# A change to a kernel

A Trainium2 kernel in Tile for eight cores. Each change is traced through the code before it is run; then its result is given, and at the end why.

## The inputs

From the reference program:

~~~python
D_MODEL = 1024
BATCH = 1
SEQ = 512
DEPTH = 2
MEM_LEN = 256
HEAD_DIM = 64
DA_HEADS = 4
DA_V_DIM = 2 * HEAD_DIM
GQ_HEADS = 8
GQ_KV_HEADS = 2
GQ_REP = GQ_HEADS // GQ_KV_HEADS
MX_HEADS = 4
MX_HEAD_DIM = 128
BRANCH_W = 512
N_BRANCHES = 3
GRID_W = 64
ROPE_THETA = 10000.0
Q_BLOCK = 128
NORM_EPS = 1e-6
N_GROUPS = 4
EXPERTS_PER_GROUP = 8
N_EXPERTS = N_GROUPS * EXPERTS_PER_GROUP
TOP_K = 2
D_EXPERT = 512
MOE_BLOCK = 128
IN_WIDTHS = (DA_HEADS * 2 * HEAD_DIM,
             DA_HEADS * 2 * HEAD_DIM,
             DA_HEADS * DA_V_DIM,
             GQ_HEADS * HEAD_DIM,
             GQ_KV_HEADS * HEAD_DIM,
             GQ_KV_HEADS * HEAD_DIM,
             MX_HEADS * MX_HEAD_DIM,
             N_BRANCHES * D_MODEL)
D_IN = sum(IN_WIDTHS)
kernel_name = 'hybrid_diffattn_axialgqa_memxattn_hiermoe'
F32 = jnp.float32
_drawn_inputs = setup_float32
def setup_float32(seed: int = 0) -> dict:
    key = jax.random.key(0)
    ks = jax.random.split(key, 32)
    def nrm(k, shape, scale):
        return jax.random.normal(k, shape, F32) * scale
    def gain(k, shape):
        return 1.0 + 0.02 * jax.random.normal(k, shape, F32)
    D = D_MODEL
    return {
        'x': nrm(ks[0], (BATCH, SEQ, D), 1.0),
        'mem': nrm(ks[1], (BATCH, MEM_LEN, D), 1.0),
        'mem_norm_g': gain(ks[2], (D,)),
        'w_mem_kv': nrm(ks[3], (D, 2 * MX_HEADS * MX_HEAD_DIM), D ** -0.5),
        'norm1_g': gain(ks[4], (DEPTH, D)),
        'w_in': nrm(ks[5], (DEPTH, D, D_IN), D ** -0.5),
        'lam_q1': nrm(ks[6], (DEPTH, HEAD_DIM), 0.1),
        'lam_k1': nrm(ks[7], (DEPTH, HEAD_DIM), 0.1),
        'lam_q2': nrm(ks[8], (DEPTH, HEAD_DIM), 0.1),
        'lam_k2': nrm(ks[9], (DEPTH, HEAD_DIM), 0.1),
        'subln_g': gain(ks[10], (DEPTH, DA_V_DIM)),
        'q_norm_g': gain(ks[11], (DEPTH, HEAD_DIM)),
        'k_norm_g': gain(ks[12], (DEPTH, HEAD_DIM)),
        'w_up_a': nrm(ks[13], (DEPTH, BRANCH_W, D), BRANCH_W ** -0.5),
        'w_up_b': nrm(ks[14], (DEPTH, BRANCH_W, D), BRANCH_W ** -0.5),
        'w_up_c': nrm(ks[15], (DEPTH, BRANCH_W, D), BRANCH_W ** -0.5),
        'w_out': nrm(ks[16], (DEPTH, D, D), D ** -0.5),
        'norm2_g': gain(ks[17], (DEPTH, D)),
        'w_router_group': nrm(ks[18], (DEPTH, D, N_GROUPS), D ** -0.5),
        'b_router_group': nrm(ks[19], (DEPTH, N_GROUPS), 0.01),
        'w_router_expert': nrm(ks[20], (DEPTH, D, N_EXPERTS), D ** -0.5),
        'b_router_expert': nrm(ks[21], (DEPTH, N_EXPERTS), 0.01),
        'w_exp_gate': nrm(ks[22], (DEPTH, N_EXPERTS, D, D_EXPERT), D ** -0.5),
        'w_exp_up': nrm(ks[23], (DEPTH, N_EXPERTS, D, D_EXPERT), D ** -0.5),
        'w_exp_down': nrm(ks[24], (DEPTH, N_EXPERTS, D_EXPERT, D), D_EXPERT ** -0.5),
        'final_norm_g': gain(ks[25], (D,)),
    }
def setup_float32(seed=0):
    import zlib
    import numpy as np
    out = dict(_drawn_inputs(seed))
    spreads = {}
    factors = {'mem_norm_g': 4.774,
     'q_norm_g': 5.048,
     'k_norm_g': 5.954,
     'b_router_group': 4.12,
     'b_router_expert': 3.202,
     'final_norm_g': 7.845,
     'lam_q2': 4.334,
     'subln_g': 2.837}
    for name, (base, spread) in spreads.items():
        noise = np.random.default_rng([zlib.crc32(name.encode()), seed]).standard_normal(out[name].shape)
        drawn = base * np.exp(spread * noise) if base else spread * noise
        out[name] = __import__('jax').numpy.asarray(drawn.astype(out[name].dtype))
    for name, factor in factors.items():
        out[name] = (out[name] * factor).astype(out[name].dtype)
    return out
def setup_inputs():
    return {k: jnp.asarray(v).astype(jnp.bfloat16) for k, v in setup_float32(0).items()}
~~~

## The kernel

This version passes the check below. Parts that the changes do not touch are left out, as marked.

~~~python
import math
import numpy as np
import concourse.bass as bass
import concourse.tile as tile
from concourse import mybir
F16 = mybir.dt.float16
BF = mybir.dt.bfloat16
F32 = mybir.dt.float32
I32 = mybir.dt.int32
AF = mybir.ActivationFunctionType
ALU = mybir.AluOpType
AX = mybir.AxisListType
ET = mybir.EngineType
RG = [list(range(8))]
EPS = 1e-6
ALL = (ET.Pool, ET.Activation, ET.PE, ET.DVE, ET.SP)
def input_shard_spec():
    return {"x": (None, ("core_a", "core_b", "hbm"), None)}
def _tables():
    tok = 4 * np.arange(128)[:, None] + np.arange(4)[None, :]
    inv1 = 10000.0 ** (-np.arange(0, 64, 2) / 64.0)
    a1 = tok[:, :, None] * inv1
    inv2 = 10000.0 ** (-np.arange(0, 32, 2) / 32.0)
    a2 = np.concatenate([(tok // 64)[:, :, None] * inv2, (tok % 64)[:, :, None] * inv2], -1)
    def blocks(a):
        c, s = np.cos(a), np.sin(a)
        return np.stack([np.concatenate([c, c], -1), np.concatenate([-s, s], -1)], 1)
    return np.ascontiguousarray(np.stack([blocks(a1), blocks(a2)])).astype(np.float16)
def kernel(tc, ins, outs):
    nc = tc.nc
    PE, V, A, G, SP = nc.tensor, nc.vector, nc.scalar, nc.gpsimd, nc.sync
    DEP = mybir.DependencyInfo(mybir.DependencyClass.Sync, mybir.DependencyReason.DATA)
    def after(a, b):
        tc.add_manual_dep(a.ins, b.ins.name, DEP, reason="gate")
# ... lines 35 to 66 left out
    small = np.ascontiguousarray(np.broadcast_to(np.tile(64.0 + 64.0 * np.arange(7), 4)[None, :], (128, 28))).astype(np.float16)
# ... lines 68 to 75 left out
    ):
        def ps32(name="ps", shape=(128, 512)):
            return psp.tile(list(shape), F32, name=name, tag="ps")
        def ps16(name="pt", shape=(128, 1024)):
            return psp.tile(list(shape), F16, name=name, tag="ps")
        def S(shape, dt, name, tag=None):
            return sb.tile(shape, dt, name=name, tag=tag or name)
        recent = []
        def load(out, in_, gate=None, deep=3):
            m = SP.dma_start(out=out, in_=in_)
            if gate is not None:
                after(m, gate)
            if len(recent) >= deep:
                after(m, recent[-deep])
            recent.append(m)
            return m
        xb = S([64, 1024], BF, "xb", "mp")
        SP.dma_start(out=xb[:], in_=ins["x"][0])
        c_a = cp.tile([128, 256], F16, name="c_a")
        SP.dma_start(out=c_a[:], in_=d_cst[:, 0:256])
        c_b = cp.tile([128, 512], F16, name="c_b")
# ... lines 97 to 101 left out
        mhalf = cp.tile([128, 8], F32, name="mhalf")
        V.memset(mhalf[:], -0.5)
        junk = cp.tile([128, 8], F16, name="junk")
        A.activation(out=junk[:], in_=mhalf[:], func=AF.Square)
        graw = [cp.tile([n, 128], BF, name=f"graw{i}") for i, n in enumerate((24, 18))]
        A.dma_start(out=graw[0][0:16, :], in_=ins["norm1_g"][:, :].rearrange("l (k p) -> (l k) p", p=128))
        A.dma_start(out=graw[0][16:24, :], in_=ins["mem_norm_g"][:].rearrange("(k p) -> k p", p=128))
        w4 = wp.tile([128, 8, 512], BF, name="w4")
        wg = wp.tile([128, 8, 384], BF, name="wg")
        wup = wp.tile([128, 12, 128], BF, name="wup")
        wo = wp.tile([128, 1024], BF, name="wo")
        xg_ = wp.tile([128, 4, 8, 512], BF, name="w_eg")
        xu_ = wp.tile([128, 4, 8, 512], BF, name="w_eu")
        xd_ = wp.tile([128, 4, 4, 1024], BF, name="w_ed")
        def w_in(l):
            return ins["w_in"][l].rearrange("(k p) c -> p k c", p=128)
        def load_qkv(l, half=None, gate=None, deep=3):
            for kh in (range(2) if half is None else (half,)):
                for lo, n, off in ((0, 128, sp_q), (128, 64, sp_ka), (192, 64, sp_kb), (256, 64, sp_va), (320, 64, sp_vb)):
                    load(w4[:, 4 * kh:4 * kh + 4, lo:lo + n], w_in(l)[:, 4 * kh:4 * kh + 4, bass.ds(off, n)], gate, deep)
        def load_cq(l, gate=None, deep=3):
            load(w4[:, :, 384:512], w_in(l)[:, :, bass.ds(sp_pair * 128 + 2304, 128)], gate, deep)
        def load_gates(l, gate=None):
            v = ins["w_in"][l].rearrange("(k p) c -> p k c", p=128)
            for b in (2, 0, 1):
                load(wg[:, :, 128 * b:128 * b + 128], v[:, :, bass.ds(sp_pid * 128 + 2816 + 1024 * b, 128)], gate)
        def load_mid(l, gate=None):
            for b, nm in enumerate(("w_up_a", "w_up_b", "w_up_c")):
                load(wup[:, 4 * b:4 * b + 4, :], ins[nm][l].rearrange("(f p) c -> p f c", p=128)[:, :, bass.ds(sp_pid * 128, 128)], gate)
            load(wo[:], ins["w_out"][l, bass.ds(sp_pid * 128, 128), :], gate)
        def expert_loads(l):
            for nms in (("w_exp_gate", "w_exp_up"), ("w_exp_down",)):
                for j in range(4):
                    for nm in nms:
                        dst = dict(w_exp_gate=xg_, w_exp_up=xu_, w_exp_down=xd_)[nm]
                        vw = ins[nm][l, bass.ds(sp_pid + 8 * j, 1)].rearrange("o (k p) c -> p (o k) c", p=128)
                        n = vw.shape[1] // 4
                        for h in range(4):
                            yield dst[:, j, n * h:n * h + n, :], vw[:, n * h:n * h + n, :]
        queues = [expert_loads(l) for l in range(2)]
        def load_exp(l, n, gate=None):
            for _ in range(n):
                nxt = next(queues[l], None)
                if nxt:
                    load(nxt[0], nxt[1], gate, 5)
        memb = xd_[:, 3, 0:2, :]
        wmk = xd_[:, 3, 2:4, :].rearrange("p a (b c) -> p (a b) c", c=256)
        tyt = cp.tile([128, 16], F32, name="tyt")
        tR = cp.tile([128, 2, 4, 64], F16, name="tR")
        gqk = cp.tile([128, 2, 2, 64], BF, name="gqk")
# ... lines 152 to 155 left out
        brow = cp.tile([64, 2, 36], BF, name="brow")
        sml = cp.tile([128, 28], F16, name="sml")
        g2r = cp.tile([64, 1024], BF, name="g2r")
        def next_loads(gate):
            after(SP.dma_start(out=tyt[:], in_=d_ty[bass.ds(sp_gqa, 1)].rearrange("o p c -> p (o c)")), gate)
            SP.dma_start(out=tR[:], in_=d_rope[bass.ds(sp_gqa, 1)].rearrange("o p s t e -> p (o s) t e"))
            SP.dma_start(out=gqk[:, :, 0], in_=ins["q_norm_g"][:, :].partition_broadcast(128))
            SP.dma_start(out=gqk[:, :, 1], in_=ins["k_norm_g"][:, :].partition_broadcast(128))
            load_qkv(0, 1, None, 99)
# ... lines 165 to 179 left out
            SP.dma_start(out=brow[:, :, 0:4], in_=ins["b_router_group"][:, :].partition_broadcast(64))
            SP.dma_start(out=brow[:, :, 4:36], in_=ins["b_router_expert"][:, :].partition_broadcast(64))
            SP.dma_start(out=sml[:], in_=d_small[:, :])
            load_mid(0)
            SP.dma_start(out=g2r[:], in_=ins["norm2_g"][0].partition_broadcast(64))
            load_exp(0, 6)
        x16f = cp.tile([128, 1024], F16, name="x16")
        V.memset(x16f[64:128, :], 0.0)
        x16 = x16f[0:64, :]
        gcol = cp.tile([128, 42], F32, name="gcol")
        def gains(i):
            n = (24, 18)[i]
            ps = ps32("psg")
            PE.matmul(ps[:, 0:n], lhsT=graw[i][:], rhs=idn[0:n, 0:n], start=True, stop=True)
            V.tensor_copy(out=gcol[:, 24 * i:24 * i + n], in_=ps[:, 0:n])
        def warm(n):
            ps = ps32("psw")
            for i in range(2 * n):
                PE.matmul(ps[:, 256 * (i % 2):256 * (i % 2) + 256], lhsT=idn, rhs=c_a[:], start=True, stop=True)
        def rstd_of(ss, n, cols, scale, nm):
            ms = S([n, cols], F32, "ms" + nm)
            V.tensor_scalar(out=ms[:], in0=ss, scalar1=scale, scalar2=EPS, op0=ALU.mult, op1=ALU.add)
            r = S([n, cols], F32, "rs" + nm)
            G.tensor_tensor(out=r[:], in0=ms[:], in1=mhalf[0:n, 0:cols], op=ALU.pow)
            return r
        def x_squares(srcs, flip=False):
            ss = S([64, 2], F32, "ss")
            st = S([64, 1], F32, "st")
            sq = [S([64, 512], F16, f"sq{h}", ("sqh", "ptm_")[h]) for h in range(2)]
            first = 1 if flip else 0
            for h in (first, 1 - first):
                A.activation(out=sq[h][:], in_=srcs[h], func=AF.Square, scale=1.0 / 32, accum_out=ss[:, h:h + 1])
                if h == first:
                    V.tensor_scalar(out=st[:], in0=ss[:, h:h + 1], scalar1=EPS, scalar2=None, op0=ALU.add)
            return ss[:, 1 - first:2 - first], st
        def x_pow(ss):
            r = S([64, 1], F32, "rsx")
            ms = S([64, 1], F32, "msx")
            V.tensor_tensor(out=ms[:], in0=ss[0], in1=ss[1][:], op=ALU.add)
            mark["pow"] = G.tensor_tensor(out=r[:], in0=ms[:], in1=mhalf[0:64, 0:1], op=ALU.pow)
            return r
        gsub, wr, mco = {}, {}, {}
        tB = cp.tile([128, 2, 4, 4, 64], F16, name="tB")
        def prep_rope(l):
            if l == 0:
                V.tensor_scalar(out=gqk[:], in0=gqk[:], scalar1=tyt[:, 0:1], scalar2=tyt[:, 1:2], op0=ALU.mult, op1=ALU.add)
            t = tB
            for b in range(4):
                gv = gqk[:, l, b // 2]
                V.tensor_tensor(out=t[:, 0, :, b], in0=tR[:, 0], in1=gv.unsqueeze(1).to_broadcast([128, 4, 64]), op=ALU.mult)
                for h in range(2):
                    V.tensor_tensor(out=t[:, 1, :, b, 32 * h:32 * h + 32], in0=tR[:, 1, :, 32 * h:32 * h + 32],
                                    in1=gv[:, 32 - 32 * h:64 - 32 * h].unsqueeze(1).to_broadcast([128, 4, 32]), op=ALU.mult)
        def prep_lam():
            lp = S([128, 2, 2, 64], F32, "lp", "dgm")
            for i in range(2):
                G.tensor_tensor(out=lp[:, i], in0=lamv[:, 2 * i], in1=lamv[:, 2 * i + 1], op=ALU.mult)
            yield
            ls = cp.tile([128, 2, 2], F32, name="ls")
            V.reduce_sum(out=ls[:], in_=lp[:], axis=AX.X)
            A.activation(out=ls[:], in_=ls[:], func=AF.Exp)
            for l in range(2):
                yield
                li = 0.8 - 0.6 * math.exp(-0.3 * l)
                t = cp.tile([128, 1], F32, name=f"nlam{l}")
                V.tensor_tensor(out=t[:], in0=ls[:, 1, l:l + 1], in1=ls[:, 0, l:l + 1], op=ALU.subtract)
                V.tensor_scalar(out=t[:], in0=t[:], scalar1=-li, scalar2=None, op0=ALU.add)
                m = cp.tile([128, 4], F32, name=f"mco{l}")
                V.scalar_tensor_tensor(out=m[:], in0=tyt[:, 10:14], scalar=t[:], in1=tyt[:, 6:10], op0=ALU.mult, op1=ALU.add)
                mco[l] = m
                g_ = cp.tile([128, 1], F32, name=f"gsub{l}")
                V.tensor_scalar(out=g_[:], in0=gcol[:, 40 + l:41 + l], scalar1=1.0 - li, scalar2=tyt[:, 1:2], op0=ALU.mult, op1=ALU.mult)
                V.tensor_tensor(out=g_[:], in0=g_[:], in1=tyt[:, 0:1], op=ALU.add)
                gsub[l] = g_
            yield
        bias = cp.tile([64, 2, 36], F32, name="bias")
        def prep_router():
            for l in range(2):
                w_ = cp.tile([128, 8, 36], F16, name=f"wr{l}")
                V.tensor_copy(out=w_[:, :, 0:4], in_=wr_raw[:, l, 0:32].rearrange("p (k c) -> p k c", c=4))
                V.tensor_copy(out=w_[:, :, 4:36].rearrange("p k (c j) -> p k c j", j=4),
                              in_=wr_raw[:, l, 32:288].rearrange("p (k j c) -> p k c j", j=4, c=8))
                wr[l] = w_
            V.tensor_copy(out=bias[:, :, 0:4], in_=brow[:, :, 0:4])
            for l in range(2):
                V.tensor_copy(out=bias[:, l, 4:36].rearrange("p (c j) -> p c j", j=4),
                              in_=brow[:, l, 4:36].rearrange("p (j c) -> p c j", j=4))
        v_sb = cp.tile([128, 4, 129], F16, name="v_sb")
        V.memset(v_sb[:, :, 128:129], 1.0)
        mv_sb = cp.tile([128, 2, 128], F16, name="mv_sb")
        mkT = cp.tile([128, 256], F16, name="mkT")
        cq_ = cp.tile([128, 2, 6], F32, name="cumq")
        V.memset(cq_[:], 0.0)
        mhz = cp.tile([128, 1], F32, name="mhz")
        V.memset(mhz[:], 0.0)
        zero = cp.tile([128, 1], F16, name="zero")
        V.memset(zero[:], 0.0)
        sqr = cp.tile([128, 2, 3, 65], BF, name="sqr")
        V.memset(sqr[:, :, :, 64:65], EPS)
        qz = cp.tile([128, 2, 512], F16, name="qz")
        for i in range(2):
# ... lines 281 to 283 left out
        def h_send(l, get_r):
            hT = [S([128, 8, 64, 4], F16, f"hT{h}", f"hx{h}") for h in range(2)]
            rt = S([128, 4, 1], F32, "rt")
            with tc.collective(replica_groups=RG, shared_outs=[hT[0][:], hT[1][:], rt[:]], sems=3) as cc:
                srcs = get_r()
                if l:
                    V.tensor_copy(out=x16[:, 0:512], in_=srcs[0])
                    A.copy(out=x16[:, 512:1024], in_=srcs[1])
                    xs = x16
                else:
                    gains(0)
                    xs = xb[:]
                for h in range(2):
                    ps = ps32("psh", (128, 4, 64))
                    for k in range(4):
                        PE.matmul(ps[:, k], lhsT=xs[:, 512 * h + 128 * k:512 * h + 128 * k + 128], rhs=idn[0:64, 0:64], start=True, stop=True)
                    msg = S([128, 64, 4], F16, f"hmsg{h}", ("cqs", "om")[h])
                    m = V.tensor_tensor(out=msg[:], in0=ps[:].rearrange("p k t -> p t k"),
                                    in1=gcol[:, 8 * l + 4 * h:8 * l + 4 * h + 4].unsqueeze(1).to_broadcast([128, 64, 4]), op=ALU.mult)
                    cc.remote_dma_broadcast_einops(hT[h][:], msg[:], remote_sem=cc.sems[h], repeat="R p t k -> S p R t k")
                    if h and l == 0:
                        next_loads(m)
                ss = x_squares(srcs)
                r = x_pow(ss)
                if l:
                    load_cq(1, mark["pow"])
                    load_gates(1)
                cc.remote_dma_broadcast_einops(rt[:], r[:], remote_sem=cc.sems[2], repeat="R (u t) d -> S (R u) t d", sizes=dict(t=4, u=16))
                if l:
                    warm(9)
# ... lines 314 to 318 left out
                for h in range(2):
                    cc.wait_inc(cc.sems[h], 16, acquire=[hT[h][:]])
                cc.wait_inc(cc.sems[2], 16, acquire=[rt[:]])
            return [t[:].rearrange("p r (u t) k -> p t (r u) k", t=4) for t in hT], rt
        def mem_norm():
            ss = cp.tile([128, 2], F32, name="mss")
            sq = S([128, 1024], F16, "msq", "mp")
            A.activation(out=sq[:], in_=memb[:, 0], func=AF.Square, accum_out=ss[:, 0:1])
            sq = S([128, 1024], F16, "msq1", "t1")
            V.scalar_tensor_tensor(out=sq[:], in0=memb[:, 1], scalar=1.0, in1=memb[:, 1], op0=ALU.mult, op1=ALU.mult, accum_out=ss[:, 1:2])
            r = rstd_of(ss[:], 128, 2, 1.0 / 1024, "mem")
# ... lines 330 to 366 left out
        def attention(l, hT, rt):
            oT = [S([128, 8, 256], F16, f"oT{b}", ("xa0", "xa1", "oT2")[b]) for b in range(3)]
            rp = [S([128, 2, 1024], F16, f"rq{h}") for h in range(2)]
            with tc.collective(replica_groups=RG, shared_outs=[t[:] for t in oT + rp], sems=5) as cc:
                pss = attend(l, hT, rt, oT, rp, cc)
            return lambda: sum_finish(pss, rp, (((0, 1), (0, 1)), ((2, 3), (0, 1))))
        def attend(l, hT, rt, oT, rp, cc):
# ... lines 374 to 384 left out
            def proj_c(kh):
                for k in range(4):
                    PE.matmul(pc[:, 0:256], lhsT=w4[:, 4 * kh + k, 384:512], rhs=hT[kh][:, bass.ds(pe_hf * 2, 2), :, k],
                              start=(kh == 0 and k == 0), stop=(kh == 1 and k == 3))
# ... lines 389 to 414 left out
            def pows(js, cs):
                G.tensor_tensor(out=rr[:, js, cs], in0=ssr[:, js, cs],
                                in1=tyt[:, 2:2 + cs.stop - cs.start].unsqueeze(1).to_broadcast([128, 2, cs.stop - cs.start]), op=ALU.pow)
            def k_diag(j):
                V.tensor_scalar(out=dk[:, j], in0=idn, scalar1=rr[:, j, 2:3], scalar2=None, op0=ALU.mult)
            def q_diag(j):
                A.activation(out=dq[:, 0, j], in_=idn, func=AF.Copy, scale=rr[:, j, 0:1])
                V.tensor_scalar(out=dq[:, 1, j], in0=idn, scalar1=rr[:, j, 1:2], scalar2=None, op0=ALU.mult)
            def ropes(j):
                V.tensor_tensor(out=t1[:, j], in0=raw[:, j], in1=tB[:, 0, j], op=ALU.mult)
                V.tensor_tensor(out=t2[:, j].rearrange("p b (h e) -> p b h e", h=2),
                                in0=raw[:, j].rearrange("p b (h e) -> p b h e", h=2)[:, :, ::-1, :],
                                in1=tB[:, 1, j].rearrange("p b (h e) -> p b h e", h=2), op=ALU.mult)
# ... lines 428 to 432 left out
            def square(j):
                A.activation(out=sqr[:, j % 2, :, 0:64], in_=raw[:, j, 0:3], func=AF.Square, scale=0.125)
            def sumsq(j):
                square(j)
                V.reduce_sum(out=ssr[:, j], in_=sqr[:, j % 2], axis=AX.X)
# ... lines 438 to 462 left out
            def flush():
                while tanhs:
                    b, ps = tanhs.pop(0)
                    V.tensor_tensor(out=tg[:, b], in0=ps[:], in1=rrow[:], op=ALU.mult)
                    A.activation(out=tg[:, b], in_=tg[:, b], func=AF.Tanh, scale=0.5 / 16)
            def gates():
                for b in (2, 0, 1):
                    gp = ps32("psgt") if b == 0 else psq.tile([128, 512], F32, name="psgt", tag="gt")
                    for kh in range(2):
                        for k in range(4):
                            PE.matmul(gp[:], lhsT=wg[:, 4 * kh + k, 128 * b:128 * b + 128], rhs=hT[kh][:, :, :, k],
                                      start=(kh == 0 and k == 0), stop=(kh == 1 and k == 3))
                            if kh == 1 and k == 3:
                                tanhs.append((b, gp))
                            yield
            gate_steps = gates()
            def fill(n):
                for _ in range(n):
                    next(gate_steps, None)
            om = S([128, 3, 256], F16, "om")
            def mem_scores():
                ps = ps32("pss")
                for q in range(2):
                    PE.matmul(ps[:, 256 * q:256 * q + 256], lhsT=qTm[:, 128 * q:128 * q + 128], rhs=mkT[:], start=True, stop=True)
                return ps
            def mem_max(ps):
                nm = S([128, 2], F32, "nmm")
                V.tensor_reduce(out=nm[:], in_=ps[:].rearrange("p (q m) -> p q m", q=2), axis=AX.X, op=ALU.max, negate=True)
                V.tensor_tensor(out=nm[:], in0=nm[:], in1=rc_[:], op=ALU.mult)
                return nm
            pm_ = S([128, 2, 256], F16, "pm_", "ptm_")
            sm_ = S([128, 2], F32, "smm")
            def mem_exp(ps, nm):
                for q in range(2):
                    A.activation(out=pm_[:, q], in_=ps[:, 256 * q:256 * q + 256], func=AF.Exp, bias=nm[:, q:q + 1],
                                 scale=rc_[:, q:q + 1], accum_out=sm_[:, q:q + 1])
            def mem_scale():
                V.reciprocal(out=sm_[:], in_=sm_[:])
                G.tensor_tensor(out=pm_[:], in0=pm_[:], in1=sm_[:].unsqueeze(2).to_broadcast([128, 2, 256]), op=ALU.mult)
            pmT = S([128, 2, 256], F16, "pmT", "sqh")
            def mem_tr():
                px = ps16("pxm")
                for kt in range(2):
                    for q in range(2):
                        PE.transpose(px[:, 256 * kt + 128 * q:256 * kt + 128 * q + 128], pm_[:, q, 128 * kt:128 * kt + 128], idn)
                V.tensor_copy(out=pmT[:].rearrange("p a b -> p (a b)"), in_=px[:, 0:512])
            def mem_out():
                ps = ps32("pso")
                for kt in range(2):
                    PE.matmul(ps[:, 0:256], lhsT=mv_sb[:, kt], rhs=pmT[:, kt], start=(kt == 0), stop=(kt == 1))
                V.tensor_copy(out=om[:, 2], in_=ps[:, 0:256])
                cc.remote_dma_broadcast_einops(oT[2][:], om[:, 2], remote_sem=cc.sems[2], repeat="R p q -> S p R q")
            kT = S([128, 512], F16, "kT")
            def tr_q(pr):
                px = ps32("ptq")
                for q in range(2):
                    for i in range(2):
                        for n, t in enumerate((t1, t2)):
                            PE.matmul(px[64 * i:64 * i + 64, 128 * q:128 * q + 128], lhsT=t[:, 2 * pr + q, i], rhs=dq[:, i, 2 * pr + q],
                                      start=(n == 0), stop=(n == 1))
                if pr:
                    A.mul(out=qz[0:64, 0, 256 * pr:256 * pr + 256], in_=px[0:64, 0:256], mul=0.125)
                else:
                    V.tensor_scalar(out=qz[0:64, 0, 256 * pr:256 * pr + 256], in0=px[0:64, 0:256], scalar1=0.125, scalar2=None, op0=ALU.mult)
                A.mul(out=qz[64:128, 1, 256 * pr:256 * pr + 256], in_=px[64:128, 0:256], mul=0.125)
            def tr_k(pr):
                px = ps32("ptk")
                for q in range(2):
                    for i, t in enumerate((t1, t2)):
                        PE.matmul(px[:, 128 * q:128 * q + 128], lhsT=t[:, 2 * pr + q, 2:4].rearrange("p a e -> p (a e)"), rhs=dk[:, 2 * pr + q],
                                  start=(i == 0), stop=(i == 1))
                A.copy(out=kT[:, 256 * pr:256 * pr + 256], in_=px[:, 0:256])
            PT = [S([128, 2, 4, 256], F16, f"PT{h}", f"y16{'ab'[h]}") for h in range(2)]
            nm = S([128, 4, 2], F32, "nm")
            co = S([128, 4, 4], F32, "co")
            O = {}
            def score(hf, i):
                for j in (2 * hf, 2 * hf + 1):
                    ps = ps32("pss")
                    PE.matmul(ps[:], lhsT=qz[:, i, 128 * j:128 * j + 128], rhs=kT[:], start=True, stop=True)
                    n_ = nm[:, j, i:i + 1]
                    V.tensor_reduce(out=n_, in_=ps[:], axis=AX.X, op=ALU.max, negate=True)
                    if hf or i:
                        G.tensor_tensor(out=dq[:, i, j], in0=idn, in1=n_.to_broadcast([128, 128]), op=ALU.mult)
            def first_diags():
                for j in range(2):
                    A.activation(out=dq[:, 0, j], in_=idn, func=AF.Copy, scale=nm[:, j, 0:1])
            def probs(hf, i):
                for kp in range(2):
                    ps = ps32("pst", (128, 2, 256))
                    for kk in range(2):
                        kt = 2 * kp + kk
                        PE.matmul(ps[:, kk], lhsT=kT[:, 128 * kt:128 * kt + 128], rhs=qz[:, i, 256 * hf:256 * hf + 256], start=True, stop=False)
                        PE.matmul(ps[:, kk], lhsT=ones, rhs=dq[:, i, 2 * hf:2 * hf + 2].rearrange("p j q -> p (j q)"), start=False, stop=True)
                    A.activation(out=PT[hf][:, i, 2 * kp:2 * kp + 2], in_=ps[:], func=AF.Exp)
# ... lines 558 to 561 left out
            def pv(hf, i):
                for jj in range(2):
                    j = 2 * hf + jj
                    if i == 0:
                        O[j] = ps32("pO")
                    for kt in range(4):
                        PE.matmul(O[j][:, 129 * i:129 * i + 129], lhsT=PT[hf][:, i, kt, 128 * jj:128 * jj + 128], rhs=v_sb[:, kt],
                                  start=(kt == 0), stop=(kt == 3))
# ... lines 570 to 585 left out
            def fin2(hf):
                jk = S([128, 128], F16, "jk", "cqs")
                jk2 = S([128, 128], F16, "jk2")
                A.activation(out=jk[:], in_=oa[:, 2 * hf], func=AF.Square, accum_out=ssa[:, 2 * hf:2 * hf + 1])
                o = oa[:, 2 * hf + 1]
                V.scalar_tensor_tensor(out=jk2[:], in0=o, scalar=1.0, in1=o, op0=ALU.mult, op1=ALU.mult, accum_out=ssa[:, 2 * hf + 1:2 * hf + 2])
            def fin2b(hf):
                s_ = ssa[:, 2 * hf:2 * hf + 2]
                r_ = rsa[:, 2 * hf:2 * hf + 2]
                V.tensor_scalar(out=s_, in0=s_, scalar1=1.0 / 128, scalar2=EPS, op0=ALU.mult, op1=ALU.add)
                G.tensor_tensor(out=r_, in0=s_, in1=tyt[:, 14:15].to_broadcast([128, 2]), op=ALU.pow)
            def fin3(hf):
                for j in (2 * hf, 2 * hf + 1):
                    if hf:
                        V.tensor_scalar(out=ot[:, j], in0=oa[:, j], scalar1=rsa[:, j:j + 1], scalar2=None, op0=ALU.mult)
                    else:
                        A.activation(out=ot[:, j], in_=oa[:, j], func=AF.Copy, scale=rsa[:, j:j + 1])
            def finish(pr):
                px = ps16("pto")
                for q in range(2):
                    mark["fin", l] = PE.transpose(px[:, 128 * q:128 * q + 128], ot[:, 2 * pr + q], idn)
                V.tensor_scalar(out=om[:, pr], in0=px[:, 0:256], scalar1=gsub[l][:], scalar2=None, op0=ALU.mult)
                cc.remote_dma_broadcast_einops(oT[pr][:], om[:, pr], remote_sem=cc.sems[pr], repeat="R p q -> S p R q")
# ... lines 609 to 611 left out
            def up(pr, gy):
                ps = ps32("psu")
                for b in range(2):
                    for f in range(4):
                        m = PE.matmul(ps[:, 256 * b:256 * b + 256], lhsT=wup[:, 4 * b + f], rhs=oT[pr][:, 4 * b + f, :], start=(f == 0), stop=(f == 3))
                mark["up", l, pr] = m
                V.scalar_tensor_tensor(out=gy[:], in0=tg[:, 0:2, 256 * pr:256 * pr + 256], scalar=1.0,
                                       in1=ps[:].rearrange("p (b q) -> p b q", b=2), op0=ALU.add, op1=ALU.mult)
                V.tensor_tensor(out=gy[:, 0], in0=gy[:, 0], in1=gy[:, 1], op=ALU.add)
                V.tensor_tensor(out=mn[:, 256 * pr:256 * pr + 256], in0=gy[:, 0], in1=mp[:, 256 * pr:256 * pr + 256], op=ALU.add)
# ... lines 622 to 654 left out
            for j in range(2, 4):
                A.activation(out=v_sb[:, j, 0:128], in_=pj[j][:, 256:384], func=AF.Copy, scale=rt[:, j])
            if l == 0:
                fill(4)
# ... lines 659 to 696 left out
            flush()
            cc.wait_inc(cc.sems[2], 16, acquire=[oT[2][:]])
            ps = ps32("psu")
            for f in range(4):
                PE.matmul(ps[:], lhsT=wup[:, 8 + f], rhs=oT[2][:, 2 * f:2 * f + 2, :], start=(f == 0), stop=(f == 3))
            V.scalar_tensor_tensor(out=mp[:], in0=tg[:, 2], scalar=1.0, in1=ps[:], op0=ALU.add, op1=ALU.mult)
            gy = [S([128, 2, 256], F16, "gy"), S([128, 2, 256], F16, "gy1", "t2")]
            for pr in range(2):
                cc.wait_inc(cc.sems[pr], 16, acquire=[oT[pr][:]])
                up(pr, gy[pr])
            wout(0)
# ... lines 708 to 710 left out
            for pr in range(2):
                cc.wait_inc(cc.sems[3 + pr], 16, acquire=[rp[pr][:]])
            return out
        at = lambda v, p: v[p[0][0] // 2][:, p[0][0] % 2:p[0][-1] % 2 + 1, 512 * p[1][0]:512 * p[1][-1] + 512]
        def sum_start():
            pss = [ps32("psx") for h in range(2)]
            for h in range(2):
                PE.matmul(pss[h][0:64, :], lhsT=idn[:, 0:64], rhs=x16f[:, 512 * h:512 * h + 512], start=True, stop=False)
            return pss
        def sum_finish(pss, rp, pieces):
            for i, (ts, hs) in enumerate(pieces):
                for h in hs:
                    for t in ts:
                        m = PE.matmul(pss[h][0:64, :], lhsT=sel_r[:, t], rhs=rp[t // 2][:, t % 2, 512 * h:512 * h + 512],
                                  start=False, stop=(t == 3))
                        if i == 0 and h == 0 and t == 0:
                            mark["sum"] = m
            out = [p[0:64, :] for p in pss]
            return out
        def reduce_into_x(produce, y, pieces):
            rp = [S([128, 2, 1024], F16, f"rp{h}", f"hx{h}") for h in range(2)]
            with tc.collective(replica_groups=RG, shared_outs=[rp[0][:], rp[1][:]], sems=len(pieces)) as cc:
                for i, ts in enumerate(pieces):
                    produce(ts)
                    cc.remote_dma_broadcast_einops(at(rp, ts), at(y, ts), remote_sem=cc.sems[i], rearrange="R (S u) t d -> S (R u) t d")
                pss = sum_start()
                for i, ts in enumerate(pieces):
                    cc.wait_inc(cc.sems[i], 16, acquire=[at(rp, ts)])
            return lambda: sum_finish(pss, rp, pieces)
        def moe(l, get_r):
            xg = S([64, 1024], F16, "xg", "kT")
            h16 = S([64, 1024], F16, "h16", "mp")
            ys = [S([128, 2, 1024], F16, f"y{h}", f"y16{'ab'[h]}") for h in range(2)]
            xa = [S([128, 4, 512], F16, f"xa{h}") for h in range(2)]
            wu = S([128, 4, 4], F32, "wu")
            wi = S([128, 4, 1], F32, "wi")
            wc = S([128, 4, 4], F32, "wc")
            with tc.collective(replica_groups=RG, shared_outs=[xa[0][:], xa[1][:], wu[:], wi[:]], sems=4) as cc:
                srcs = get_r()
                load_exp(l, 5, mark["sum"])
                xT = S([128, 8, 64], F16, "xT", "mn")
                def scaled(h):
                    V.tensor_tensor(out=xg[:, 512 * h:512 * h + 512], in0=srcs[h], in1=g2r[:, 512 * h:512 * h + 512], op=ALU.mult)
                    ps = ps32("psxt", (128, 4, 64))
                    for k in range(4):
                        PE.matmul(ps[:, k], lhsT=xg[:, 512 * h + k:512 * h + 512:4], rhs=idn[0:64, 0:64], start=True, stop=True)
                    return ps
                tok = dict(repeat="R (u t) d -> S (R u) t d", sizes=dict(t=4, u=16))
                def normed(h):
                    V.tensor_scalar(out=h16[:, 512 * h:512 * h + 512], in0=xg[:, 512 * h:512 * h + 512], scalar1=r[:], scalar2=None, op0=ALU.mult)
                def send(h):
                    cc.remote_dma_broadcast_einops(xa[h][:], h16[:, 512 * h:512 * h + 512], remote_sem=cc.sems[h], **tok)
                ps = [scaled(0)]
                ss = x_squares(srcs, flip=True)
                A.copy(out=xT[:, 0:4], in_=ps[0][:])
                ps.append(scaled(1))
                r = x_pow(ss)
                A.copy(out=xT[:, 4:8], in_=ps[1][:])
                normed(0)
                send(0)
                ps = ps32("pslg")
                for k in range(8):
                    PE.matmul(ps[0:64, 0:36], lhsT=xT[:, k], rhs=wr[l][:, k], start=(k == 0), stop=(k == 7))
                lg = S([64, 36], F32, "lg")
                V.scalar_tensor_tensor(out=lg[:], in0=ps[0:64, 0:36], scalar=r[:], in1=bias[:, l], op0=ALU.mult, op1=ALU.add)
                ngm = S([64, 1], F32, "ngm")
                V.tensor_reduce(out=ngm[:], in_=lg[:, 0:4], axis=AX.X, op=ALU.max, negate=True)
                eg = S([64, 4], F32, "eg")
                sg = S([64, 1], F32, "sg")
                A.activation(out=eg[:], in_=lg[:, 0:4], func=AF.Exp, bias=ngm[:], accum_out=sg[:])
                pen = S([64, 4], F32, "pen")
                V.tensor_scalar(out=pen[:], in0=lg[:, 0:4], scalar1=ngm[:], scalar2=0.0, op0=ALU.add, op1=ALU.is_lt)
                em = S([64, 8, 4], F32, "em")
                V.scalar_tensor_tensor(out=em[:], in0=pen[:].unsqueeze(1).to_broadcast([64, 8, 4]), scalar=-1e30,
                                       in1=lg[:, 4:36].rearrange("p (c j) -> p c j", j=4), op0=ALU.mult, op1=ALU.add)
                emf = em[:].rearrange("p c j -> p (c j)")
                nv1 = S([64, 1], F32, "nv1")
                V.tensor_reduce(out=nv1[:], in_=emf, axis=AX.X, op=ALU.max, negate=True)
                m8 = S([64, 8], F32, "m8")
                V.max(out=m8[:], in_=emf)
                normed(1)
                ex = S([64, 32], F32, "ex")
                A.activation(out=ex[:], in_=emf, func=AF.Exp, bias=nv1[:])
                se = S([64, 1], F32, "se")
                wv = S([64, 32], F32, "wv")
                mark["rank"] = V.scalar_tensor_tensor(out=wv[:], in0=emf, scalar=m8[:, 1:2], in1=ex[:], op0=ALU.is_ge, op1=ALU.mult, accum_out=se[:])
                cc.remote_dma_broadcast_einops(wu[:], wv[:].rearrange("p (c j) -> p c j", j=4), remote_sem=cc.sems[2],
                                               rearrange="R (u t) S j -> S (R u) t j", sizes=dict(t=4, u=16))
                send(1)
                V.tensor_tensor(out=se[:], in0=se[:], in1=sg[:], op=ALU.mult)
                V.reciprocal(out=se[:], in_=se[:])
                cc.remote_dma_broadcast_einops(wi[:], se[:], remote_sem=cc.sems[3], **tok)
                for h in range(2):
                    cc.wait_inc(cc.sems[h], 16, acquire=[xa[h][:]])
                cc.wait_inc(cc.sems[2], 16, acquire=[wu[:]])
                cc.wait_inc(cc.sems[3], 16, acquire=[wi[:]])
            for h in range(2):
                A.copy(out=x16[:, 512 * h:512 * h + 512], in_=srcs[h])
            for h in range(2):
                for t in range(2):
# ... lines 811 to 814 left out
            ps = ps32("psrk", (128, 4, 4))
            PE.matmul(ps[:], lhsT=upp, rhs=mk[:], start=True, stop=False)
            load_exp(l, 12, mark["rank"])
            SP.dma_start(out=g2r[:], in_=(ins["final_norm_g"][:] if l else ins["norm2_g"][1]).partition_broadcast(64))
# ... lines 819 to 830 left out
            def onehot(out, p, w):
                shp = [128, p.shape[1], p.shape[2], w]
                return V.tensor_tensor(out=out, in0=iota[:, 0:w].unsqueeze(1).unsqueeze(1).to_broadcast(shp),
                                       in1=p.unsqueeze(3).to_broadcast(shp), op=ALU.is_equal)
            for i in range(2):
# ... lines 836 to 841 left out
            V.reduce_sum(out=cq_[:, 0, 2:6], in_=lt[:], axis=AX.X)
            V.tensor_tensor(out=cq_[:, 1, 2:6], in0=cq_[:, 0, 2:6], in1=cq_[:, 0, 1:5], op=ALU.add)
            cum = S([128, 4], F32, "cum")
            V.tensor_tensor(out=cum[:], in0=cq_[:, 1, 2:6], in1=cq_[:, 1, 0:4], op=ALU.add)
            nx = S([128, 1], I32, "nx")
            V.tensor_scalar(out=nx[:], in0=cum[:, 3:4], scalar1=-1.0, scalar2=0.0, op0=ALU.add, op1=ALU.max)
            ic = S([128, 1], F32, "ic")
            V.memset(ic[:], 1.0)
            xe = S([128, 8, 384], F16, "xe", "tg")
            hid = S([128, 4, 4, 64], BF, "hid", "dgm")
            def item_dispatch(idx, sl, sw, ji):
# ... lines 853 to 868 left out
                p5h = S([128, 4, 1], F16, "p5h")
                V.tensor_scalar(out=p5h[:, :, 0], in0=p5[:], scalar1=sh[:, 0:1], scalar2=-64.0, op0=ALU.subtract, op1=ALU.add)
                onehot(sl.unsqueeze(2), p5h[:], 64)
                wm4 = S([128, 4, 4], F32, "wm4")
# ... lines 873 to 875 left out
                shp = [128, 4, 2, 64]
                return V.tensor_tensor(out=sw.rearrange("p t (c s) -> p t c s", c=2), in0=sl.unsqueeze(2).to_broadcast(shp),
                                       in1=w5[:].unsqueeze(2).unsqueeze(3).to_broadcast(shp), op=ALU.mult)
            def gather(sl, xo, eng=None):
                for kk in range(2):
                    ps = ps32("psga", (128, 4, sl.shape[2]))
                    for k in range(4):
                        for t in range(4):
                            m = PE.matmul(ps[:, k], lhsT=xa[kk][:, t, 128 * k:128 * k + 128], rhs=sl[:, t], start=(t == 0), stop=(t == 3))
                    (V.tensor_copy if kk and eng is None else A.copy)(out=xo[:, 4 * kk:4 * kk + 4], in_=ps[:])
                return m
            def gate_up(c):
# ... lines 888 to 899 left out
            def item_gate_up(xi, ho):
                ps = ps32("psgu")
                for i, w in enumerate((xg_, xu_)):
                    for f in range(4):
                        for k in range(8):
                            PE.matmul(ps[:, 256 * i + 64 * f:256 * i + 64 * f + 64], lhsT=w[:, 0, k, 128 * f:128 * f + 128],
                                      rhs=xi[:, k], start=(k == 0), stop=(k == 7))
                th = S([128, 256], F32, "th5", "t2")
                A.activation(out=th[:], in_=ps[:, 0:256], func=AF.Tanh, scale=0.5)
                V.scalar_tensor_tensor(out=th[:], in0=th[:], scalar=1.0, in1=ps[:, 0:256], op0=ALU.add, op1=ALU.mult)
                V.scalar_tensor_tensor(out=ho.rearrange("p f s -> p (f s)"), in0=th[:], scalar=0.5, in1=ps[:, 256:512],
                                       op0=ALU.mult, op1=ALU.mult)
            def item_down(hi, yo):
                for h in range(2):
                    ps = ps32("psd5")
                    for f in range(2):
                        for g in range(2):
                            PE.matmul(ps[64 * g:64 * g + 64, :], lhsT=hi[:, 2 * g + f], rhs=xd_[:, 0, 2 * g + f, 512 * h:512 * h + 512],
                                      start=(f == 0), stop=(f == 1))
                    (V.tensor_copy if h else A.copy)(out=yo[:, 512 * h:512 * h + 512], in_=ps[:])
            def loop_gate_up(j, xi, hT5):
                pss = []
                for w in (xg_, xu_):
                    ps = ps32("psg5")
                    for k in range(8):
                        PE.matmul(ps[0:64, :], lhsT=xi[:, k], rhs=w[:, bass.ds(j, 1), k, :].rearrange("p o c -> p (o c)"),
                                  start=(k == 0), stop=(k == 7))
                    pss.append(ps[0:64, :])
                th = S([64, 512], F32, "thl", "t2")
                A.activation(out=th[:], in_=pss[0], func=AF.Tanh, scale=0.5)
                V.scalar_tensor_tensor(out=th[:], in0=th[:], scalar=1.0, in1=pss[0], op0=ALU.add, op1=ALU.mult)
                V.scalar_tensor_tensor(out=hT5, in0=th[:], scalar=0.5, in1=pss[1], op0=ALU.mult, op1=ALU.mult)
            def loop_tr(hT5, ho):
                px = ps16("pst5")
                for f in range(4):
                    PE.transpose(px[:, 64 * f:64 * f + 64], hT5[:, 128 * f:128 * f + 128], idn[0:64, 0:64])
                A.copy(out=ho, in_=px[:, 0:256].rearrange("p (f s) -> p f s", f=4))
            def loop_down(j, hi, yo, h):
                ps = ps32("psd5")
                for f in range(4):
                    PE.matmul(ps[0:64, :], lhsT=hi[:, f], rhs=xd_[:, bass.ds(j, 1), f, 512 * h:512 * h + 512].rearrange("p o c -> p (o c)"),
                              start=(f == 0), stop=(f == 3))
                A.copy(out=yo[:, 512 * h:512 * h + 512], in_=ps[0:64, :])
            def combine_tr(sw, co):
                px = ps16("psct")
                for t in range(4):
                    PE.transpose(px[:, 128 * t:128 * t + 128], sw[:, t], idn)
                A.copy(out=co, in_=px[:, 0:512])
            def extras():
                n = nc.values_load(nx[0:1, 0:1], min_val=0, max_val=6)
                loop = tc.For_i(0, n, 1, iteration_sync="reg_based", keep_semaphores=True, semaphores=loops[0].semaphores if loops else None)
                loops.append(loop)
                with loop:
                    slb = S([128, 4, 64], F16, "slb", "ptm_")
                    swb = S([128, 4, 128], F16, "swb", "sqh")
                    xeb = S([128, 8, 64], F16, "xeb", "tg")
                    htb = S([64, 512], F16, "htb", "cmb5")
# ... lines 957 to 966 left out
                    for h in range(2):
                        loop_down(j2, hib[:], ylb[:], h)
                        for t in range(4):
                            ps = ps32("psov")
                            PE.matmul(ps[:], lhsT=cob[0:64, 128 * t:128 * t + 128], rhs=ylb[:, 512 * h:512 * h + 512], start=True, stop=True)
                            o = ys[t // 2][:, t % 2, 512 * h:512 * h + 512]
                            V.tensor_tensor(out=o, in0=o, in1=ps[:], op=ALU.add)
                    V.tensor_scalar(out=ic[:], in0=ic[:], scalar1=1.0, scalar2=None, op0=ALU.add)
            ji = S([128, 1], I32, "ji")
            item_dispatch(mhz[:, 0:1], sel[:, :, 2, 0:64], selw[:, :, 2], ji[:])
# ... lines 977 to 980 left out
            def to_slot0(w):
                half = w.shape[2] // 2
                for h in range(2):
                    ks = slice(half * h, half * h + half)
                    V.tensor_copy(out=w[:, 0, ks], in_=w[:, bass.ds(jv, 1), ks].rearrange("p o k c -> p (o k) c"))
# ... lines 986 to 1004 left out
            for p_ in range(2):
                for h in range(2):
                    ps = ps32("psdn")
                    for f in range(4):
                        for jj in range(2):
                            m = PE.matmul(ps[64 * jj:64 * jj + 64, :], lhsT=hid[:, 2 * p_ + jj, f],
                                          rhs=xd_[:, 2 * p_ + jj, f, 512 * h:512 * h + 512], start=(f == 0), stop=(f == 3))
                    A.copy(out=ysl[:, p_, 512 * h:512 * h + 512], in_=ps[:])
                if p_ == 0:
                    to_slot0(xd_)
            item_down(hi5[:], ysl[:, 2])
            extras()
            def produce(p):
                for t in p[0]:
                    for h in p[1]:
                        ps = ps32("pscb")
                        for p_ in range(3):
                            PE.matmul(ps[:], lhsT=cmb[:, p_, 128 * t:128 * t + 128], rhs=ysl[:, p_, 512 * h:512 * h + 512],
                                      start=(p_ == 0), stop=(p_ == 2))
                        o = ys[t // 2][:, t % 2, 512 * h:512 * h + 512]
                        V.tensor_tensor(out=o, in0=o, in1=ps[:], op=ALU.add)
            return reduce_into_x(produce, ys, (((0, 1), (0, 1)), ((2,), (0, 1)), ((3,), (0,)), ((3,), (1,))))
        hT, rt = h_send(0, lambda: [xb[:, 0:512], xb[:, 512:1024]])
        for l in range(2):
            r = attention(l, hT, rt)
            r = moe(l, r)
            if l == 0:
                hT, rt = h_send(1, r)
        xf = S([64, 1024], F16, "xf", "kT")
        oall = [S([128, 4, 256], F16, f"oall{h}", ("xa0", "xa1", "rq0", "rq1")[h]) for h in range(4)]
        ob = [S([128, 4, 256], BF, f"ob{h}", ("hx0", "hx1", "y16a", "y16b")[h]) for h in range(4)]
        rb = S([128, 4, 1], F32, "rb")
        ov = outs[0][0].rearrange("(p t) d -> p t d", t=4)
        with tc.collective(replica_groups=RG, shared_outs=[t[:] for t in oall] + [rb[:]], sems=5) as cc:
            srcs = r()
            tok = dict(repeat="R (u t) d -> S (R u) t d", sizes=dict(t=4, u=16))
            for h in range(4):
                cs = slice(256 * h, 256 * h + 256)
                if h == 2:
                    ss = x_squares(srcs, flip=True)
                V.tensor_tensor(out=xf[:, cs], in0=srcs[h // 2][:, 256 * (h % 2):256 * (h % 2) + 256], in1=g2r[:, cs], op=ALU.mult)
                if h == 2:
                    r = x_pow(ss)
                    cc.remote_dma_broadcast_einops(rb[:], r[:], remote_sem=cc.sems[4], **tok)
                cc.remote_dma_broadcast_einops(oall[h][:], xf[:, cs], remote_sem=cc.sems[h], **tok)
            cc.wait_inc(cc.sems[4], 16, acquire=[rb[:]])
            for h in range(4):
                cc.wait_inc(cc.sems[h], 16, acquire=[oall[h][:]])
        for h in range(4):
            for t in (3, 0, 1, 2):
                if t > 2:
                    A.activation(out=ob[h][:, t], in_=oall[h][:, t], func=AF.Copy, scale=rb[:, t])
                else:
                    V.tensor_scalar(out=ob[h][:, t], in0=oall[h][:, t], scalar1=rb[:, t], scalar2=None, op0=ALU.mult)
            SP.dma_start(out=ov[:, :, 256 * h:256 * h + 256], in_=ob[h][:])
        tc.clear_semaphores(loops[0].semaphores)
~~~

## The check

Each version is built for the chip and then run in the instruction-level simulator with its race detector on. The run must end, and the outputs must be finite and agree with the reference within bounds. A version can fail by a data race, a semaphore race, a deadlock, NaN or inf, wrong values, a read of memory that it has not written, or a refusal by the build. The simulator fills memory that was never written with NaN and refuses most reads of bytes that still belong to an earlier tile. Tile gives a tile its slot at its first write; tiles of one tag take their slots in the order in which the code first writes them, while other ready work may be reordered; a deadlock over slots is found when the kernel is built. The race detector takes semaphore waits and drains, with what follows from them, as order. Queue order serves between TensorE's matmuls and transposes, except in the row-tile case below; on another engine it does not order a compute instruction's write after an earlier compute instruction's read, whatever the distance. It also counts as data races, when nothing orders them, two engines on one PSUM bank and 32-partition quadrant, reads included; two matmuls from different row tiles of one tiling mode into one bank and quadrant; and two Pool instructions in which different Q7 cores both read or both write the same 16 partitions, the cores being counted from each operand's start partition. A wait on an engine's compute instruction covers its earlier compute instructions. Most reads of SBUF or PSUM bytes last written under another tensor's name are refused, padding included.

## Change 1, to the kernel above

~~~diff
--- before.py
+++ after.py
@@ -204,18 +204,17 @@
             return r
         def x_squares(srcs, flip=False):
             ss = S([64, 2], F32, "ss")
-            st = S([64, 1], F32, "st")
             sq = [S([64, 512], F16, f"sq{h}", ("sqh", "ptm_")[h]) for h in range(2)]
             first = 1 if flip else 0
             for h in (first, 1 - first):
                 A.activation(out=sq[h][:], in_=srcs[h], func=AF.Square, scale=1.0 / 32, accum_out=ss[:, h:h + 1])
-                if h == first:
-                    V.tensor_scalar(out=st[:], in0=ss[:, h:h + 1], scalar1=EPS, scalar2=None, op0=ALU.add)
-            return ss[:, 1 - first:2 - first], st
+            return ss[:, first:first + 1], ss[:, 1 - first:2 - first]
         def x_pow(ss):
+            st = S([64, 1], F32, "st")
+            V.tensor_scalar(out=st[:], in0=ss[0], scalar1=EPS, scalar2=None, op0=ALU.add)
+            ms = S([64, 1], F32, "msx")
+            V.tensor_tensor(out=ms[:], in0=ss[1], in1=st[:], op=ALU.add)
             r = S([64, 1], F32, "rsx")
-            ms = S([64, 1], F32, "msx")
-            V.tensor_tensor(out=ms[:], in0=ss[0], in1=ss[1][:], op=ALU.add)
             mark["pow"] = G.tensor_tensor(out=r[:], in0=ms[:], in1=mhalf[0:64, 0:1], op=ALU.pow)
             return r
         gsub, wr, mco = {}, {}, {}
@@ -761,18 +760,18 @@
                 def send(h):
                     cc.remote_dma_broadcast_einops(xa[h][:], h16[:, 512 * h:512 * h + 512], remote_sem=cc.sems[h], **tok)
                 ps = [scaled(0)]
-                ss = x_squares(srcs, flip=True)
-                A.copy(out=xT[:, 0:4], in_=ps[0][:])
+                ss = x_squares(srcs)
                 ps.append(scaled(1))
                 r = x_pow(ss)
-                A.copy(out=xT[:, 4:8], in_=ps[1][:])
-                normed(0)
-                send(0)
+                for h in range(2):
+                    A.copy(out=xT[:, 4 * h:4 * h + 4], in_=ps[h][:])
                 ps = ps32("pslg")
                 for k in range(8):
                     PE.matmul(ps[0:64, 0:36], lhsT=xT[:, k], rhs=wr[l][:, k], start=(k == 0), stop=(k == 7))
                 lg = S([64, 36], F32, "lg")
                 V.scalar_tensor_tensor(out=lg[:], in0=ps[0:64, 0:36], scalar=r[:], in1=bias[:, l], op0=ALU.mult, op1=ALU.add)
+                normed(0)
+                send(0)
                 ngm = S([64, 1], F32, "ngm")
                 V.tensor_reduce(out=ngm[:], in_=lg[:, 0:4], axis=AX.X, op=ALU.max, negate=True)
                 eg = S([64, 4], F32, "eg")
@@ -1038,15 +1037,19 @@
         with tc.collective(replica_groups=RG, shared_outs=[t[:] for t in oall] + [rb[:]], sems=5) as cc:
             srcs = r()
             tok = dict(repeat="R (u t) d -> S (R u) t d", sizes=dict(t=4, u=16))
-            for h in range(4):
+            sq = [S([64, 512], F16, f"sqf{h}", ("sqh", "ptm_")[h]) for h in range(2)]
+            ss = S([64, 2], F32, "ssf")
+            def piece(h):
                 cs = slice(256 * h, 256 * h + 256)
-                if h == 2:
-                    ss = x_squares(srcs, flip=True)
                 V.tensor_tensor(out=xf[:, cs], in0=srcs[h // 2][:, 256 * (h % 2):256 * (h % 2) + 256], in1=g2r[:, cs], op=ALU.mult)
-                if h == 2:
-                    r = x_pow(ss)
-                    cc.remote_dma_broadcast_einops(rb[:], r[:], remote_sem=cc.sems[4], **tok)
                 cc.remote_dma_broadcast_einops(oall[h][:], xf[:, cs], remote_sem=cc.sems[h], **tok)
+            A.activation(out=sq[1][:], in_=srcs[1], func=AF.Square, scale=1.0 / 32, accum_out=ss[:, 1:2])
+            V.scalar_tensor_tensor(out=sq[0][:], in0=srcs[0], scalar=1.0 / 1024, in1=srcs[0], op0=ALU.mult, op1=ALU.mult, accum_out=ss[:, 0:1])
+            piece(0)
+            r = x_pow((ss[:, 0:1], ss[:, 1:2]))
+            cc.remote_dma_broadcast_einops(rb[:], r[:], remote_sem=cc.sems[4], **tok)
+            for h in (1, 2, 3):
+                piece(h)
             cc.wait_inc(cc.sems[4], 16, acquire=[rb[:]])
             for h in range(4):
                 cc.wait_inc(cc.sems[h], 16, acquire=[oall[h][:]])
~~~

### Trace

**Step 1, the hunks.**
- Hunk 1, `x_squares`: the tile `st` and its add leave the loop, and two columns of `ss` are returned.
- Hunk 1, `x_pow`: it now writes `st` [64,1], then `msx`, then `rsx`. Tags `ss`, `st`, `msx` and `rsx` are touched, no PSUM.
- Hunk 2, `moe`: `x_squares(srcs)` without flip; both copies into `xT` move after `x_pow`; `normed(0)` and `send(0)` move after the `lg` instruction. Buffers are `xT`, `h16`, `xa[0]`, two `psxt` PSUM tiles and `pslg`; semaphore is `cc.sems[0]`.
- Hunk 3, the tail of the kernel: new tiles `sqf0`, `sqf1` in tags `sqh`, `ptm_` and new `ssf` [64,2]. ScalarE squares `srcs[1]`, VectorE squares `srcs[0]` by `scalar_tensor_tensor`. The pieces go 0, then `rb`, then 1, 2, 3. Semaphores are `cc.sems[0..4]`.

**Step 2, `x_squares` and `x_pow`.**
With `flip=False`, `first` is 0. The loop runs h = 0, then h = 1, writing `ss[:, 0:1]` and `ss[:, 1:2]` through `accum_out`. The return is `(ss[:,0:1], ss[:,1:2])`.
In `x_pow`, `st = ss[0] + EPS`, then `ms = ss[1] + st`, then `r = ms ** -0.5`. The scale 1/32 squares to 1/1024, so `ms` is mean of squares plus EPS as before.
Are the operands legal on the engines? `ss`, `st`, `ms` come from `S`, that is pool `sb`; `G.tensor_tensor` reads `ms` and `mhalf`, both SBUF. `in1=st[:]` is an AP, and the old form `ss[1][:]` is gone with the tile it indexed.
Is `st` read before it is written? Its write is the line just above. Tile derives the VectorE to VectorE and VectorE to GpSimd waits from these accesses. Nothing is left open here.

**Step 3, callers of the pair.**
`h_send` does `ss = x_squares(srcs)` and `r = x_pow(ss)`, printed and unchanged: a tuple of two APs fits. `mark["pow"]` is still set before `load_cq(1, mark["pow"])`. Part of `h_send` is left out, but no printed line there reads `st`.

**Step 4, the `moe` order.**
`ps = [scaled(0)]`, then `x_squares`, then `ps.append(scaled(1))`. `xg` is written in columns 0:512 and 512:1024 in turn, each read by its own four matmuls.
Could holding both `psxt` tiles until after `x_pow` exhaust the `ps` tag? Live tiles are two `psx` and two `psxt`. The pool's depth is in a left-out line. The two copies wait on their matmuls, and neither the squares nor `pow` takes a new `ps` slot; `pslg` is first written after both copies in code. No instruction that frees one of the two `psxt` slots depends on a later tile of the tag. No cycle can be drawn from the printed lines.
For h = 0 the copy writes `xT[:, 0:4]` and for h = 1 `xT[:, 4:8]`, so all eight k slices exist before `lhsT=xT[:, k]` for k = 0..7.

**Step 5, the moved `normed(0)` and `send(0)`.**
`normed` reads the closure names `xg`, `r`, `h16`; `r` is bound by `r = x_pow(ss)` earlier. `send(0)` raises `cc.sems[0]`, and `cc.wait_inc(cc.sems[0], 16, acquire=[xa[0][:]])` remains once. `send(1)` still follows `normed(1)`. The rebinding `ps = ps32("pslg")` comes after the loop that reads `ps[h]`, so the list is not lost. The order of sends changes, not the count per semaphore.

**Step 6, tail: names and slots.**
`sq`, `ss` and `piece` are defined after `srcs = r()`. `r` is rebound only afterwards, by `r = x_pow(...)`. `sqf1` takes tag `ptm_`, `sqf0` takes `sqh`; each is [64,512] F16, 1 KiB per partition, the size of the tiles that `x_squares` put there. Both are write-only outputs. `ssf` adds a few bytes.
`x_pow` reads `ssf` columns 0 and 1, both written before by accumulators. For `piece`, h = 0 gives columns 0:256 of `srcs[0]`; h = 1 gives columns 256:512 of `srcs[0]`; h = 2, 3 do the same of `srcs[1]`. All of `xf` is written once. `cc.sems[0..3]` each get one send and `sems[4]` the `rb` send, with five waits of 16 kept.

**Step 7, tail: the VectorE square.**
The line is `V.scalar_tensor_tensor(out=sq[0][:], in0=srcs[0], scalar=1.0 / 1024, in1=srcs[0], op0=ALU.mult, op1=ALU.mult, accum_out=ss[:, 0:1])`. Where does `srcs[0]` live?
`srcs = r()`, with `r` returned by `moe`, that is `lambda: sum_finish(pss, rp, pieces)`. `sum_finish` returns `[p[0:64, :] for p in pss]`, and `pss = [ps32("psx") for h in range(2)]`, tiles of `psp` that matmuls write. A matmul can write only PSUM, so `srcs[0]` is in PSUM, and both tensor inputs of this instruction are the same PSUM region.
The Trainium skill's PSUM page says that a VectorE instruction may take at most one tensor input from PSUM, and that with two the second is read as zeros without any error report. The immediate scalar does not alter that.
The similar squares elsewhere do not have this shape: `mem_norm` uses `memb`, a slice of the SBUF weight tile `xd_`. The former tail squared both halves on ScalarE, which has a single tensor input. `piece` mixes PSUM `srcs` with SBUF `g2r`, one PSUM input.

**Step 8, following the value.**
With `in1` read as zero, every product is (x/1024)·0 = 0, and `ss[:, 0:1]` is 0. `x_pow` then gives `st` = EPS and `ms` = EPS + the second half's share only. For rows whose halves carry similar energy, `ms` is about half the right value, and `r` about 1.41 times too large. `rb` carries it to all cores, and `ob[h][:, t] = oall[h][:, t] * rb[:, t]` scales every output by it. The result is finite, since the other half keeps `ms` away from zero.

**Step 9, PSUM banks in the tail.**
ScalarE reads `srcs[1]`, VectorE reads `srcs[0]` in another `psx` tile, hence another bank. Later VectorE `piece(2)` reads the bank that ScalarE squared; Tile serializes same-bank pairs of two engines within a tensor. No conflict follows.

**Step 10, weighing.**
Hunks 1 and 2 hold on the printed lines. The one fault is the double PSUM input of step 7, present on every schedule. Read by the stated rule it runs silently and yields outputs about 40% too large. A refusal of the operand pair by the build is the other way it could show, and the printed lines do not decide whether such a check exists. The forecast is finite wrong values.

Verdict before the run: it gives wrong values (chance of passing: 21 in 100).

### Result

The version was refused by the build.

~~~text
AssertionError: scalar_tensor_tensor: in0 and in1 cannot both be in PSUM; an instruction reads at most one non-scalar input from PSUM (copy one to SBUF first)
~~~

## Trying a fix

Step 7 found this fault: `in0=srcs[0]` and `in1=srcs[0]` in the tail's `scalar_tensor_tensor` are the two PSUM inputs that the assertion names. The repair puts one operand into SBUF; no other printed VectorE line has two PSUM inputs.

~~~diff
--- before.py
+++ after.py
@@ -1045,5 +1045,6 @@
                 cc.remote_dma_broadcast_einops(oall[h][:], xf[:, cs], remote_sem=cc.sems[h], **tok)
             A.activation(out=sq[1][:], in_=srcs[1], func=AF.Square, scale=1.0 / 32, accum_out=ss[:, 1:2])
-            V.scalar_tensor_tensor(out=sq[0][:], in0=srcs[0], scalar=1.0 / 1024, in1=srcs[0], op0=ALU.mult, op1=ALU.mult, accum_out=ss[:, 0:1])
+            V.tensor_copy(out=sq[0][:], in_=srcs[0])
+            V.scalar_tensor_tensor(out=sq[0][:], in0=srcs[0], scalar=1.0 / 1024, in1=sq[0][:], op0=ALU.mult, op1=ALU.mult, accum_out=ss[:, 0:1])
             piece(0)
             r = x_pow((ss[:, 0:1], ss[:, 1:2]))
~~~

`in1` becomes `sq[0]` in SBUF, so one PSUM input is left. The output covers `in1` element for element, as `th` is already updated in place elsewhere. Rounding one factor to F16 barely moves a sum over 512 squares, and no tile or space is added. The remaining risk is a fault in the `moe` order that the refusal hid, such as a slot deadlock of tag `ps`; the printed lines show none, so passing is likely. Chance of passing: 88 in 100.

The patched version passed the check.

The run confirms that an SBUF `in1` cures the fault and that all three hunks as patched pass the check together; no hunk was tested alone, and the patched version was not run on a chip. Nothing of the change is taken back: VectorE still squares `srcs[0]`. It gives up the single VectorE pass over that half, and the copy rounds one factor to F16. The printed lines show no other place to mend.

## Why change 1 failed

The deciding rule is that an instruction reads at most one non-scalar input from PSUM. The message itself states it, and the Trainium skill's PSUM page gives the same limit for VectorE. Before the change, the tail called `x_squares(srcs, flip=True)`, whose `A.activation` takes one tensor input, so both halves could be read straight from PSUM.

On a chip. The build refuses this version, so no program exists and nothing reaches a chip.

The trace in hindsight. Step 7 found the right line and traced `srcs[0]` to PSUM correctly. The error is in Steps 8 and 10: the page's account of what the chip does with a second PSUM input was carried on to a numeric result, although the run must first get through the build. Step 10 named a build refusal as "the other way it could show" and then chose finite wrong values. The check lists a refusal by the build among its failures, and the memories of both operands are known when the instruction is made, so the refusal deserved more weight. That the builder holds this assertion is shown only by the message. The figures of Step 8 were not run.

Step 1 also misreads hunk 2 in a small way that does not matter here: only the copy into `xT[:, 0:4]` moves after `x_pow`, since the copy into `xT[:, 4:8]` already stood after it. Step 5 is wrong, also without effect, that the order of sends changes: before and after, `moe` sends `xa[0]`, `wu`, `xa[1]` and `wi` in that order, and only the place of `send(0)` among the computing instructions moves. The `moe` order of Steps 4 and 5 and the tail's names and slots of Step 6 are left unchanged by the patched version, which passed.

To carry over. When a VectorE instruction takes two tensor inputs, for instance a square moved there from ScalarE, trace both inputs to their pool; if both are PSUM, expect the build to refuse it before any value is computed.
